# A change to a kernel

A Trainium2 kernel in raw Bass. Each change is traced through the code before it is run; then its result is given, and at the end why.

## The inputs

From the reference program:

~~~python
D_MODEL = 1024
BATCH = 1
SEQ = 1024
DEPTH = 1
D_MIX = D_MODEL
D_POOL = D_MIX // 4
POOL_WINDOWS = (2, 4, 8, 16)
N_POOL_GROUPS = len(POOL_WINDOWS)
POOL_GROUP = D_POOL // N_POOL_GROUPS
D_RWKV = D_MIX - D_POOL
HEAD_SIZE = 64
N_RWKV_HEADS = D_RWKV // HEAD_SIZE
D_DECAY_LORA = 64
D_AAA_LORA = 64
D_GATE_LORA = 128
D_RWKV_IN = 3 * D_RWKV + D_DECAY_LORA + D_AAA_LORA + D_GATE_LORA
D_IN = D_POOL + D_RWKV_IN
N_GROUPS = 4
EXPERTS_PER_GROUP = 8
N_EXPERTS = N_GROUPS * EXPERTS_PER_GROUP
TOP_K = 2
D_EXPERT = D_MODEL // 4
ROW_BLOCK = 128
LN_EPS = 1e-5
LNX_EPS = 64e-5
DEEPNORM_ALPHA = (2.0 * DEPTH) ** 0.25
DEEPNORM_BETA = (8.0 * DEPTH) ** -0.25
DEPTH_2 = 2
CTX_LEN = 256
GRID_W = 64
Q_BLOCK = 128
ROPE_THETA = 10000.0
NORM_EPS = 1e-6
N_MIXERS = 2
GQA_HEADS = 16
GQA_KV_HEADS = 4
GQA_GROUP = GQA_HEADS // GQA_KV_HEADS
GQA_HEAD_DIM = 64
GQA_WIDTH = GQA_HEADS * GQA_HEAD_DIM
GQA_KV_WIDTH = GQA_KV_HEADS * GQA_HEAD_DIM
GQA_CTX_COLS = 2 * GQA_KV_WIDTH
def setup_inputs(seed=0):
    out = dict(first_inputs(seed))
    for name, value in second_inputs(seed + 1).items():
        if name != "x":
            out[name + "_2"] = value
    return out
def setup_inputs(seed=0):
    import zlib
    import numpy as np
    out = dict(_drawn_inputs(seed))
    spreads = {}
    factors = {'w_up': 3.086,
     'a0': 4.536,
     'k_k': 4.469,
     'k_a': 3.454,
     'lnx_b': 8.0,
     'ln1_b': 3.837,
     'router_group_b': 7.924,
     'router_expert_b': 8.0,
     'ln2_b': 5.457,
     'ctx_2': 8.0,
     'c_ctx_2': 3.705,
     'l0_b_mod_2': 8.0,
     'l0_norm_2': 8.0,
     'l0_q_norm_2': 8.0,
     'l0_k_norm_2': 8.0,
     'l1_b_mod_2': 8.0,
     'l1_norm_2': 8.0,
     'l1_kv_a_norm_2': 8.0,
     'l1_q_a_norm_2': 8.0,
     'l1_w_q_b_2': 4.369,
     'l1_q_norm_2': 8.0,
     'l1_k_nope_norm_2': 8.0,
     'l1_k_rope_norm_2': 8.0}
    for name, (base, spread) in spreads.items():
        noise = np.random.default_rng([zlib.crc32(name.encode()), seed]).standard_normal(out[name].shape)
        drawn = base * np.exp(spread * noise) if base else spread * noise
        out[name] = __import__('jax').numpy.asarray(drawn.astype(out[name].dtype))
    for name, factor in factors.items():
        out[name] = (out[name] * factor).astype(out[name].dtype)
    return out
~~~

## The kernel

This version passes the check below. Parts that the changes do not touch are left out, as marked.

~~~python
import itertools
import math
from contextlib import ExitStack
import numpy as np
import concourse.bass as bass
from concourse import mybir
F32 = mybir.dt.float32
I32 = mybir.dt.int32
U32 = mybir.dt.uint32
ALU = mybir.AluOpType
ACT = mybir.ActivationFunctionType
AX = mybir.AxisListType.X
P = 128
S = 1024
# ... lines 15 to 59 left out
def rope_tables():
    out = []
    for rot in (64, 32):
        rows = S // 64
        row = np.repeat(np.arange(rows, dtype=np.float32), 64)
        col = np.tile(np.arange(64, dtype=np.float32), rows)
# ... lines 66 to 74 left out
        out.append(np.concatenate([np.cos(ang), sn], axis=-1).astype(np.float32))
# ... lines 76 to 79 left out
    def up(self, by=1):
        self.n += by
        return self.sem, by
# ... lines 83 to 86 left out
class Unit:
    def __init__(self, e):
        self.e, self.known = e, {}
    def wait_ge(self, sem, value):
        if value > 0 and self.known.get(id(sem), 0) < value:
            self.known[id(sem)] = value
            self.e.wait_ge(sem, value)
# ... lines 94 to 99 left out
        self.ps = ctx.enter_context(nc.psum_tensor("ps", [P, 4096], F32))
        self.free = [FREE] * 8
# ... lines 102 to 109 left out
    def bank(self, i, n=512):
        return self.ps[:, 512 * i:512 * i + n]
# ... lines 112 to 115 left out
        self.free = [FREE] * 8
def walk(order, *engines):
    for step in order:
        for engine in engines:
# ... lines 120 to 145 left out
def mixers(k, a, dr, c_tok):
# ... lines 147 to 188 left out
    at = k.f(at_o, 16 * 384).rearrange("p (u s t) -> p u s t", u=16, s=3)
# ... lines 190 to 203 left out
    G = [k.f(sm_o + 256, 128), k.f(sm_o + 384, 128)]
# ... lines 205 to 214 left out
    turned, projected, summed, product = k.flags("turned", "projected", "summed", "product")
# ... lines 216 to 223 left out
    free = k.free
# ... lines 225 to 306 left out
    def pe_program(kind, *x):
# ... lines 308 to 364 left out
        elif kind == "tail_turn":
            f, n = x
            src, ready = ((bT, t["bT"]), (kT, t["kT"]), (vT, t["vT"]))[n // 2]
            b = 4 + n % 2
            pe.wait_ge(*ready)
# ... lines 370 to 516 left out
    def act_program(kind, *x):
# ... lines 518 to 523 left out
        elif kind == "shift":
# ... lines 525 to 531 left out
            for half in range(2):
                act.wait_ge(*t["proj", half])
                act.e.activation(raw[:, 1 + 512 * half:513 + 512 * half], k.bank(6 + half), ACT.Copy)
                act.e.activation(dst[:, half_of(half)], k.bank(6 + half), ACT.Copy, scale=om[:, m:m + 1]).then_inc(*evac_a.up())
# ... lines 536 to 550 left out
        elif kind == "lora_mm":
# ... lines 552 to 556 left out
            act.e.activation(T[1][:, half_of(half)], k.bank(5), ACT.Sigmoid, bias=pc[:, 26 + f:27 + f]).then_inc(*act_out.up())
# ... lines 558 to 562 left out
        elif kind == "kk_rsqrt":
# ... lines 564 to 566 left out
            act.e.activation(T[3], T[3], ACT.Exp, scale=-0.5).then_inc(*act_out.up())
            t["kkr"] = act_out.at
        elif kind == "decay_p":
            fc = fcs[x[0] % 2]
            act.wait_ge(*t["fcp"])
            act.e.activation(fc[:, 16:24], fc[:, 8:16], ACT.Exp, scale=-CDEC).then_inc(*act_out.up())
            t["fc", x[0]] = act_out.at
        elif kind == "exps":
            act.wait_ge(*t["ctr"])
            act.e.activation(T[0], T[0], ACT.Exp, scale=-CDEC).then_inc(*act_out.up())
            t["ex"] = act_out.at
            act.wait_ge(*t["kn"])
            act.e.activation(T[3], T[4], ACT.Exp, scale=-CDEC).then_inc(*act_out.up())
            t["ep"] = act_out.at
            act.e.activation(T[4], T[4], ACT.Exp, scale=CDEC).then_inc(*act_out.up())
# ... lines 582 to 603 left out
        elif kind == "merge_a":
            g, lv = x
            if lv:
                act.wait_ge(*t["mm", g])
                act.e.activation(by_head(Ms, g), M_(g), ACT.Copy).then_inc(*masked.up())
                t["M free", g] = t["Ms", g] = masked.at
        elif kind == "join_a":
            g, = x
            act.wait_ge(*t["mm", g])
# ... lines 613 to 632 left out
        elif kind == "fin_exp":
            f, half = x
            act.wait_ge(*t["lnd", half])
            act.e.activation(fsq[:, half_of(half)], fsq[:, half_of(half)], ACT.Exp, scale=-0.5).then_inc(*act_out.up())
            t["rstd", half] = act_out.at
    def dve_program(kind, *x):
# ... lines 639 to 788 left out
        elif kind == "merge_a":
            g, lv = x
            lu = slice(8 * g, 8 * g + 8)
            if lv == 0:
                dve.wait_ge(*t["mm", g])
# ... lines 794 to 962 left out
    ahead.last = t["fin"]
# ... lines 964 to 983 left out
class Modulation:
# ... lines 985 to 988 left out
        self.bias = [k.f(o + 8192 + 512 * j, 512) for j in range(2)]
# ... lines 990 to 1014 left out
    def act_fetch(self, i):
        s, js = i % 2, slice(512 * (i % 6), 512 * (i % 6) + 512)
        wv = self.a[f"l{i // 6}_w_mod_2"].rearrange("(p k) n -> p k n", k=8)
        if i >= 2:
            self.k.act.wait_ge(*self.t["mm", i - 2])
        self.k.act.e.dma_start(self.wm[s], wv[:, :, js]).then_inc(*self.w_in[s].up(16))
        self.t["w", i] = self.w_in[s].at
    def act_fetch_bias(self, i):
# ... lines 1023 to 1025 left out
        self.k.act.e.dma_start(self.bias[s][0:2, :], self.a[f"l{i // 6}_b_mod_2"][js].partition_broadcast(2)).then_inc(*self.b_in[s].up(16))
        self.t["b", i] = self.b_in[s].at
    def pe_product(self, i, bank):
# ... lines 1029 to 1036 left out
        self.t["mm", i] = self.made.at
    def act_gather(self, i, bank):
        act, s = self.k.act, i % 2
        act.wait_ge(*self.t["mm", i])
# ... lines 1041 to 1048 left out
    def dve_add(self, i, bank):
# ... lines 1050 to 1052 left out
        dve.e.tensor_tensor(self.row[s][0:2, :], self.k.bank(bank)[0:2, :], self.bias[s][0:2, :], ALU.add).then_inc(*self.added.up())
# ... lines 1054 to 1059 left out
class Ahead:
# ... lines 1061 to 1073 left out
    def bank(self, n, half):
        return 6 + half if n == 2 else 2 * (n % 2) + half
# ... lines 1076 to 1099 left out
    def fetch_norm(self):
        for dst, name in zip(self.gb, ("ln1_g", "ln1_b")):
            self.k.sp.e.dma_start(dst, self.a[name][0].partition_broadcast(P)).then_inc(*self.norm_in.up(16))
        self.t["norm"] = self.norm_in.at
def out_and_norm(k, a, dr, c_tok, ahead):
# ... lines 1105 to 1108 left out
    free = k.free
# ... lines 1110 to 1112 left out
    done, turned, dve_out, pool_out, evac_a, evac_v = k.flags("product", "turned", "dve_out", "pool_out", "evac_a", "evac_v")
# ... lines 1114 to 1118 left out
    def rows(n):
        return [("sum", n, 0), ("sum", n, 1), ("norm", n), ("scale", n)]
    def routed(n):
        return [("turn", n), ("route", n)]
# ... lines 1123 to 1126 left out
    order += product(6) + rows(6) + [("turn", 5)]
    order += product(7)[:2] + [("sum", 7, 0)] + product(7)[2:] + [("sum", 7, 1), ("norm", 7), ("scale", 7), ("route", 5)] + routed(6) + routed(7)
    made = []
    def pe_program(kind, *x):
        if kind == "product":
            n, half, part = x
            for kk in range(max(4 * part, 0 if n > 2 else 7), 4 * part + 4):
                if kk == 7:
                    pe.wait_ge(*ahead.last)
                ins = ahead.pe_product(n, half, kk)
            if part == 1:
                ins.then_inc(*done.up())
                t["mm", n, half] = done.at
        elif kind == "turn":
            n = x[0]
            pe.wait_ge(*t["h", n])
            for h in range(2):
# ... lines 1144 to 1148 left out
                t["turn", h] = turned.at
            t["hturn", n % 2] = turned.at
        elif kind == "route":
# ... lines 1152 to 1157 left out
            ins.then_inc(*done.up())
            t["logits"] = t["hT", n % 2] = done.at
    def act_program(kind, *x):
        if kind == "turn":
# ... lines 1162 to 1164 left out
            for h in range(2):
                act.wait_ge(*t["turn", h])
                act.e.activation(hT[n % 2][:, 4 * h:4 * h + 4, :], k.bank(4 + h).rearrange("p (j t) -> p j t", j=4), ACT.Copy).then_inc(*evac_a.up())
                free[4 + h] = t["hTready"] = evac_a.at
        elif kind == "modulation":
            made.append(Modulation(k, a, dr, (ahead.scanned, ahead.last)))
    def dve_program(kind, *x):
        if kind == "sum":
# ... lines 1173 to 1179 left out
            dve.wait_ge(*t["mm", n, half])
            dve.e.scalar_tensor_tensor(out=hr[s][:, hs], in0=xr[s][:, hs], scalar=ALPHA, in1=k.bank(ahead.bank(n, half)), op0=ALU.mult, op1=ALU.add).then_inc(*evac_v.up())
            free[ahead.bank(n, half)] = t["sum"] = evac_v.at
        elif kind == "norm":
            t["rstd"] = layer_norm_stats(k, hr[x[0] % 2], small[x[0] % 2], [t["sum"]])
        elif kind == "scale":
# ... lines 1186 to 1204 left out
    def pool_program(kind, *x):
        if kind == "scale" and x[0] < NT - 1:
# ... lines 1207 to 1211 left out
    def sp_program(kind, *x):
        if kind == "sum" and x[1] == 1 and x[0] + 2 < NT:
            sp.wait_ge(*t["sum"])
            ahead.fetch_x(x[0] + 2)
        elif kind == "scale":
# ... lines 1217 to 1222 left out
def experts(k, a, dr, c_tok, mod, keys):
# ... lines 1224 to 1241 left out
    free = k.free
# ... lines 1243 to 1247 left out
    smal = [k.f(take(32), 32) for _ in range(2)]
    later = take(4096)
    gb = [k.f(take(1024), 1024) for _ in range(2)]
    si = [k.f(take(256), 256) for _ in range(2)]
    hT = [k.f(take(256), 256).rearrange("p (k t) -> p k t", k=2) for _ in range(2)]
    assert o <= O_WG, o
    NW, NX = 4, 3
    o = O_WG
    xb = [k.f(take(1024), 1024) for _ in range(2)] + [gb[0]]
    gw = [k.f(take(2048), 2048) for _ in range(3)]
    assert o == O_KV, o
    gw, uw, dw = gw + [k.f(take(2048), 2048)], [k.f(take(2048), 2048)], [k.f(take(2048), 2048)]
    uw, dw = [k.f(take(2048), 2048) for _ in range(3)] + uw, [k.f(take(2048), 2048) for _ in range(3)] + dw
# ... lines 1261 to 1291 left out
    place = k.f(later + 2048, 2048).rearrange("p (c b) -> p c b", c=16)
# ... lines 1293 to 1302 left out
    def act_exp(x, ready):
        act.wait_ge(*ready)
# ... lines 1305 to 1314 left out
    def dve_one_hots(ohg, ohs):
        for OHk, oh in zip(OH, ohs):
# ... lines 1317 to 1336 left out
    def pe_counts(ready):
        flat = OHs.rearrange("p n e -> p (n e)")
        pe.wait_ge(*ready)
# ... lines 1340 to 1384 left out
    def dve_row_hots():
# ... lines 1386 to 1401 left out
        dve.e.tensor_tensor(place, bc(pc, 2, 128), bc(k.f(C_IP, 128), 1, 16), ALU.is_equal).then_inc(*route_v.up())
        return route_v.at
    def pe_rows(ready):
        pe.wait_ge(*ready)
        pe.wait_ge(*free[2])
        for c in range(16):
            ins = pe.e.matmul(k.bank(2)[:, 0:NBLK], place[:, c, :], block[:, c, :], start=c == 0, stop=c == 15)
# ... lines 1409 to 1455 left out
    turned, product, evac_v, evac_a, hidden = k.flags("turned", "product", "evac_v", "evac_a", "masked")
# ... lines 1457 to 1478 left out
    order = [("turn", 0)]
    for b in range(NBLK + 1):
        if b < NBLK:
            order.append(("gate", b))
        if b:
            order.append(("hid", b - 1))
        if b == NBLK:
            order.append(("ahead", 5))
        if b < NBLK:
            if b + 1 < NBLK:
                order.append(("turn", b + 1))
            order.append(("up", b))
        if b:
            order.append(("down", b - 1))
# ... lines 1493 to 1501 left out
    def pe_program(kind, b):
# ... lines 1503 to 1505 left out
        elif kind == "turn":
            pe.wait_ge(*t["xb", b])
            for h in range(2):
# ... lines 1509 to 1512 left out
                t["turn", h] = t["xfree", b % NX] = turned.at
        elif kind in ("gate", "up"):
# ... lines 1515 to 1541 left out
    def act_program(kind, b):
# ... lines 1543 to 1548 left out
        elif kind == "turn":
            act.wait_ge(*t["turn", 1])
# ... lines 1551 to 1568 left out
    def dve_program(kind, b):
# ... lines 1570 to 1572 left out
        elif kind == "turn":
            dve.wait_ge(*t["turn", 0])
# ... lines 1575 to 1587 left out
    def pool_program(kind, b):
        if kind == "ahead":
            keys.pool_ahead(b)
        elif kind == "turn" and b + NX < NBLK:
# ... lines 1592 to 1608 left out
    done = [t["wfree", w] for w in range(NW)] + [t["y", 0], t["y", 1]]
    ys = [(xb[0], xb[1])] + [(x[:, 0:1024], x[:, 1024:2048]) for x in gw[0:3]]
    return Combine(k, a, dr, desti, wt2, t_wt, [k.f(later + 1024 * i, 1024) for i in range(4)], gb, ys, smal, done)
class Combine:
    def __init__(self, k, a, dr, desti, wt2, t_wt, hx, gb, ys, small, done):
        self.k, self.a, self.dr, self.desti, self.wt2, self.t_wt = k, a, dr, desti, wt2, t_wt
        self.hx, self.gb, self.ys, self.small, self.done = hx, gb, ys, small, done
# ... lines 1616 to 1620 left out
        self.norm_in, self.weighed, self.step, self.rooted = k.flags("lora_in", "y_scaled", "dve_out", "pool_out")
# ... lines 1622 to 1624 left out
    def sp_norm(self):
        for tok in self.done:
            self.k.sp.wait_ge(*tok)
        for dst, name in zip(self.gb, ("ln2_g", "ln2_b")):
# ... lines 1629 to 1635 left out
    def pool_rows(self, n):
        pool, s = self.k.pool, n % 4
        for tok in self.done:
# ... lines 1639 to 1645 left out
    def act_weigh(self, n):
# ... lines 1647 to 1649 left out
        act.e.activation(y1, y1, ACT.Copy, scale=self.wt2[:, 0, n:n + 1]).then_inc(*self.weighed.up())
        self.t["y1", n] = self.weighed.at
    def dve_weigh(self, n):
# ... lines 1653 to 1656 left out
        dve.e.scalar_tensor_tensor(out=y1, in0=y2, scalar=self.wt2[:, 1, n:n + 1], in1=y1, op0=ALU.mult, op1=ALU.add).then_inc(*self.step.up())
        dve.wait_ge(*self.step.at)
        dve.wait_ge(*self.t["h_in", n])
        dve.e.scalar_tensor_tensor(out=self.hx[s], in0=self.hx[s], scalar=ALPHA, in1=y1, op0=ALU.mult, op1=ALU.add).then_inc(*self.step.up())
        self.t["y", s] = self.step.at
    def dve_stats(self, n):
# ... lines 1663 to 1665 left out
        dve.e.bn_stats(small[:, 6:12], h[:, 512:1024]).then_inc(*self.step.up())
        dve.wait_ge(*self.step.at)
        dve.e.bn_aggr(small[:, 12:14], small[:, 0:12]).then_inc(*self.step.up())
        dve.wait_ge(*self.step.at)
        dve.e.tensor_scalar(small[:, 14:15], small[:, 13:14], 1e-5, None, ALU.add).then_inc(*self.step.up())
        self.t["var", n] = self.step.at
# ... lines 1672 to 1676 left out
    def dve_norm(self, n):
        dve, h, small = self.k.dve, self.hx[n % 4], self.small[n % 2]
        dve.wait_ge(*self.norm_in.at)
        dve.e.scalar_tensor_tensor(out=h, in0=h, scalar=small[:, 12:13], in1=self.gb[0], op0=ALU.subtract, op1=ALU.mult).then_inc(*self.step.up())
        dve.wait_ge(*self.step.at)
        dve.wait_ge(*self.t["rstd", n])
        dve.e.scalar_tensor_tensor(out=h, in0=h, scalar=small[:, 14:15], in1=self.gb[1], op0=ALU.mult, op1=ALU.add).then_inc(*self.step.up())
        self.t["x1", n % 4] = self.t["normed", n] = self.step.at
# ... lines 1685 to 1690 left out
NTT = CTX + NT
def slots(steps):
    for s in steps:
# ... lines 1694 to 1696 left out
def rest(n):
    return itertools.repeat(None, n)
def dve_inv_rms(k, rs, ss, scale, flag):
    k.dve.e.tensor_scalar(rs, ss, scale, 1e-6, ALU.mult, ALU.add).then_inc(*flag.up())
def pool_root(k, rs, flag):
    k.pool.e.tensor_tensor(rs, rs, k.f(C_NH, rs.shape[1]), ALU.pow).then_inc(*flag.up())
class Columns:
    def __init__(self, k, a, dr, l, cols, nw):
        self.k, self.a, self.dr, self.l, self.cols, self.nw = k, a, dr, l, cols, nw
    def load(self, unit, ready=()):
        k, l, col_in = self.k, self.l, self.k.flag("cc_in")
        for tok in ready:
            unit.wait_ge(*tok)
        unit.e.dma_start(self.nw, self.a[f"l{l}_norm_2"].rearrange("(p k) -> p k", k=8)).then_inc(*col_in.up(16))
        for s in range(2):
            for q in range(2):
                unit.e.dma_start(self.cols[s][:, q, :], self.dr["mod"][l, s, D - D * q:2 * D - D * q].rearrange("(p k) -> p k", k=8)).then_inc(*col_in.up(16))
        self.loaded = col_in.at
    def dve_scale(self):
        k, step = self.k, self.k.flag("dve_out")
        k.dve.wait_ge(*self.loaded)
        for s in range(2):
            k.dve.e.tensor_scalar(self.cols[s][:, 0, :], self.cols[s][:, 0, :], 1.0, None, ALU.add).then_inc(*step.up())
            k.dve.wait_ge(*step.at)
            k.dve.e.tensor_tensor(self.cols[s][:, 0, :], self.cols[s][:, 0, :], self.nw, ALU.mult).then_inc(*step.up())
        self.ready = step.at
class Feed:
    def __init__(self, k, srcs, xbuf, junk, small, hTs, columns, banks):
        self.k, self.srcs, self.x, self.junk, self.small = k, srcs, xbuf, junk, small
        self.hTs, self.columns, self.banks = hTs, columns, banks
        self.x_free = [FREE] * len(xbuf)
        self.h_free = [FREE] * len(hTs)
        self.junk_free = FREE
        self.loads = self.turns = 0
        self.slot, self.t, self.place, self.row, self.own_banks = {}, {}, {}, {}, {}
        self.x_in = k.flags("x_in0", "x_in1")
        self.squared, self.mean, self.root, self.divided, self.turned, self.out_v, self.out_a = k.flags(
            "f_squared", "f_mean", "f_root", "f_divided", "f_turned", "f_out_v", "f_out_a")
    def take(self, key, row, ready):
        self.slot[key] = self.loads % 2
        self.loads += 1
        self.row[key], self.t["x", key] = row, ready
# ... lines 1739 to 1767 left out
    def bank(self, key, h):
        banks = self.own_banks.get(key, self.banks)
        return banks[h % len(banks)]
    def pe_turn(self, key, h):
        k, s = self.k, self.slot[key]
        if h == 0:
            self.place[key] = self.turns % len(self.hTs)
# ... lines 1775 to 1780 left out
        ins.then_inc(*self.turned.up())
        self.t["turn", h] = self.x_free[s] = self.turned.at
    def dve_turn(self, key, side):
        k, b, col, p = self.k, self.bank(key, 0), self.columns.cols[side], self.place[key]
        k.dve.wait_ge(*self.t["turn", 0])
        k.dve.wait_ge(*self.h_free[p])
        k.dve.wait_ge(*self.columns.ready)
        for j in range(4):
# ... lines 1789 to 1794 stand in the diff
        k.act.wait_ge(*self.h_free[p])
        k.act.wait_ge(*self.columns.ready)
        for j in range(4 * h, 4 * h + 4):
            ins = k.act.e.activation(self.hTs[p][:, j, :], k.bank(b)[:, 128 * (j % 4):128 * (j % 4) + 128], ACT.Identity, scale=col[:, 0, j:j + 1], bias=col[:, 1, j:j + 1])
        ins.then_inc(*self.out_a.up())
        k.free[b] = self.t["va"[h], key] = self.out_a.at
def pool_rotate(k, x, tmp, sin, H, R, flag):
    x5 = x.rearrange("p h (a b c) -> p h a b c", a=2, b=2)
    t5 = tmp.rearrange("p h (a b c) -> p h a b c", a=2, b=2)
# ... lines 1804 to 1807 left out
class Pairs:
# ... lines 1809 to 1818 left out
    def cols(self, g, b):
# ... lines 1820 to 1837 left out
    def act_exp(self, g, b):
# ... lines 1839 to 1841 left out
        act.e.activation(self.Pb[g % 2][:, self.cols(g, b)], self.k.ps[:, self.cols(g, b)], ACT.Exp, bias=self.mx[:, i:i + 1], scale=-1.0,
# ... lines 1843 to 1855 left out
    def pe_turn(self, g, u, other=False):
        k, nk, bank = self.k, self.pairs[g][2], self.turn_bank(u, other)
# ... lines 1858 to 1863 left out
        self.t["turn"] = self.p_free[g % 2] = self.turned.at
    def act_turn(self, g, u, other=False):
        k, xs, bank = self.k, self.part(g, u), self.turn_bank(u, other)
        k.act.wait_ge(*self.t["turn"])
        k.act.wait_ge(*self.pt_free)
        k.act.e.activation(self.PT[:, xs[0]:xs[-1] + 1, :], k.bank(bank)[:, 0:128 * len(xs)].rearrange("p (j t) -> p j t", j=len(xs)), ACT.Copy).then_inc(*self.pt_a.up())
        self.t["pt_a"] = self.pt_a.at
        self.turned_out(bank, self.pt_a.at)
    def dve_turn(self, g, u, other=False):
        k, xs, bank = self.k, self.part(g, u), self.turn_bank(u, other)
        k.dve.wait_ge(*self.t["turn"])
        k.dve.wait_ge(*self.pt_free)
        k.dve.e.tensor_copy(self.PT[:, xs[0]:xs[-1] + 1, :], k.bank(bank)[:, 0:128 * len(xs)].rearrange("p (j t) -> p j t", j=len(xs))).then_inc(*self.pt_v.up())
        self.t["pt_v"] = self.pt_v.at
        self.turned_out(bank, self.pt_v.at)
    def pe_weigh(self, g, values):
# ... lines 1880 to 1882 left out
        k.pe.wait_ge(*self.t.get("pt_a", FREE))
        k.pe.wait_ge(*self.t.get("pt_v", FREE))
# ... lines 1885 to 1890 left out
class Keys:
    def __init__(self, k, a, dr):
# ... lines 1893 to 1899 left out
        self.hT, self.ogT = (new(1024).rearrange("p (k t) -> p k t", k=8) for _ in range(2))
# ... lines 1901 to 1905 left out
        self.qb, self.tmp, self.qT, self.OT = (new(1024) for _ in range(4))
        self.Pb = [new(2560), new(2560)]
        self.wkv = k.f(o - 4096, 4096).rearrange("p (k n) -> p k n", k=8)
        cols = [new(16).rearrange("p (q k) -> p q k", q=2) for _ in range(2)]
        self.qn, self.kn = new(64), new(64)
        self.rs, self.ss, self.mx, self.rsum, self.rin = (new(16) for _ in range(5))
        small = [new(1), new(1)]
        self.columns = Columns(k, a, dr, 0, cols, new(8))
# ... lines 1914 to 1921 left out
        self.feed = Feed(k, self.srcs, self.xb, self.jk, small, [self.hT, self.ogT], self.columns, (4, 5))
        self.kv_in, self.row_in = k.flags("wo_in0", "par_in")
        self.feed.own_banks[0] = (7, 1)
    def sp_ahead(self, j, routed, dead):
        sp, a = self.k.sp, self.a
        if j == 0:
            self.columns.load(sp, routed)
# ... lines 1929 to 1941 left out
    def act_ahead(self, j):
# ... lines 1943 to 1945 left out
        elif j == 5:
            self.feed.act_turn(0, 1)
    def dve_ahead(self, j):
        if j == 3:
            self.columns.dve_scale()
# ... lines 1951 to 1955 left out
        elif j == 5:
            self.feed.dve_turn(0, 1)
# ... lines 1958 to 1961 left out
def gqa(k, a, dr, c_tok, keys, comb, mod, m, ahead):
    pe, act, dve, pool, sp = k.pe, k.act, k.dve, k.pool, k.sp
    free = k.free
    ident = k.f(C_ID, 128)
    feed, wkv, kT, V, Pb, gates, rope = keys.feed, keys.wkv, keys.kT, keys.V, keys.Pb, keys.gates, keys.rope
# ... lines 1967 to 1979 left out
    product, turned, normed, evac_v, evac_a, rooted, squared = k.flags(
        "product", "turned", "dve_out", "evac_v", "evac_a", "pool_out", "act_out")
# ... lines 1982 to 1985 left out
    def side(n):
        return 1 if n < CTX else 0
# ... lines 1988 to 1991 left out
    def keys_order(rounds):
        for m in rounds:
# ... lines 1994 to 2025 left out
            if 0 < m < NTT:
                yield ("turn", m)
            if m == NTT - 1:
                yield ("turn", 0)
# ... lines 2030 to 2055 left out
    def pe_keys(kind, i=None):
        if kind == "turn":
            feed.pe_turn(i, 0)
            feed.pe_turn(i, 1)
        elif kind == "kv":
            p = feed.place[i]
# ... lines 2062 to 2064 left out
            for kk in range(8):
                if kk == 4:
                    pe.wait_ge(*feed.t["a", i])
                ins = pe.e.matmul(k.bank(i % 2), feed.hTs[p][:, kk, :], wkv[:, kk, :], start=kk == 0, stop=kk == 7)
            ins.then_inc(*product.up())
            t["kv"] = feed.h_free[p] = product.at
# ... lines 2071 to 2081 left out
    def act_keys(kind, i=None):
# ... lines 2083 to 2097 left out
        elif kind == "turn":
            for h in range(1 if i < CTX else 0, 2):
                feed.act_turn(i, side(i), h)
# ... lines 2101 to 2112 left out
    def dve_keys(kind, i=None):
        if kind == "turn" and i < CTX:
            feed.dve_turn(i, side(i))
# ... lines 2116 to 2155 left out
    def pool_keys(kind, i=None):
# ... lines 2157 to 2170 left out
    def sp_keys(kind, i=None):
# ... lines 2172 to 2186 left out
        elif kind == "weights" and i in (7, 8):
            j = i - 7
            sp.wait_ge(*mod.t["mm", 10 + j])
# ... lines 2190 to 2202 left out
    feed.own_banks[0] = (7, 2)
    walk(keys_order(range(NTT)), pe_keys, act_keys, dve_keys, pool_keys, sp_keys)
    feed.banks = (5,)
    feed.junk = tmp
# ... lines 2207 to 2214 left out
    def query_slots(n):
        out = [[("turnh", n, 0)], [], [("turne", n, 0), ("turnh", n, 1)], [], [("turne", n, 1)]] if n else []
        for half in range(2):
            for kk in range(8):
                out.append([("mmq", n, half, kk)])
            out.append([("qe", n, half)])
        return out
    def gate_slots(n):
        out = []
        for half in range(2):
            out += [[("mmg", n, half, kk)] for kk in range(8)] + [[("ge", n, half)]]
        out[1].append(("qsquare", n))
        out[3].append(("qsum", n))
        out[5].append(("qscale", n))
        out[6].append(("qnorm", n))
        if n >= CTX:
            out[12].append(("qcos", n))
            out[13].append(("qadd", n))
        return out
    def out_slots(n):
        out = []
        for half in range(2):
            out += [[("mmo", n, half, kk)] for kk in range(8)] + [[("oe", n, half)]]
        out[-1].append(("store", n))
# ... lines 2239 to 2241 left out
    def joined(*lists):
        out = []
        for steps in lists:
            if out:
                out[-1] = out[-1] + steps[0]
                out += steps[1:]
            else:
                out += steps
        return out
    def latent_slots():
        hold = [("hold",)]
        steps = [[("fetch",)], hold, hold, hold, [("square", 0), ("square", 1)], [("columns",)] + hold, [("mean", 0), ("mean", 1)], hold,
                 [("divide", 0), ("divide", 1)], hold, [("turnh", (0, 0))], [("turne", (0, 0)), ("turnh", (0, 1))],
                 [("turne", (0, 1)), ("load", 2), ("fetch2",), ("turnh", (1, 0))], [("turne", (1, 0)), ("turnh", (1, 1))], [("turne", (1, 1))]]
        return [[("lat",) + x for x in slot] for slot in steps]
    def window(n):
        turn1, turn0 = [[("qturn", n, 1)], [], [("qTe", n, 1)]], [[("qturn", n + 1, 0)], [], [("qTe", n + 1, 0)]]
        if n + 1 == NTT:
            o = out_slots(n - 1)
            for place, name in ((4, "square"), (7, "mean"), (10, "divide")):
                o[place].append(("lat", name, 2))
            out = joined(turn1, latent_slots(), gate_turns(n - 1), o)
        elif n == 0:
            out = joined(turn1, query_slots(n + 1), gate_slots(n + 1), turn0)
        else:
            q, o = query_slots(n + 1), out_slots(n - 1)
            out = joined(turn1, q[:14], gate_turns(n - 1), q[14:], gate_slots(n + 1), o[:9], turn0, o[9:])
        if n + 2 < NTT:
            out[0].append(("load", n + 2))
            for place, name in ((-16 if n else -9, "square"), (-13 if n else -6, "mean"), (-9 if n else -3, "divide")):
# ... lines 2272 to 2289 stand in the diff
        return out
    def places(g):
        return max(st.parts(g), 2) if g >= 0 else 2
    def exp_at(g, b):
        return 1 + b if places(g) > 2 else 0
    def everything():
        G = len(st.pairs)
        yield from (("late",) + x for x in keys_order((NTT,)))
        for i, slot in enumerate(joined(query_slots(0), gate_slots(0), [[("qturn", 0, 0)], [("qTe", 0, 0)]])):
            if i == 8:
                yield from (("late",) + x for x in keys_order((NTT + 1,)))
                yield ("keys_end",)
            yield from slot
        todo, place = [], 0
        for g in range(-1, G + 1):
# ... lines 2305 to 2311 stand in the diff
                if (g - 1) % 4 == 3:
                    yield ("consume", st.pairs[g - 1][0], (g - 1) // 4 % 2, g - 1)
            if g < G:
                for u in range(places(g)):
                    if g >= 0 and u < st.parts(g):
                        yield ("pturn", g, u, n + 1 == NTT and place >= len(todo))
                    if place < len(todo):
                        yield from todo[place]
                    place += 1
# ... lines 2321 to 2336 left out
    def pe_product(lhs, w, half, kk, ready):
        for tok in ready:
            pe.wait_ge(*tok)
        pe.wait_ge(*free[5])
        ins = pe.e.matmul(k.bank(5), lhs[:, kk, :], w[:, kk, 512 * half:512 * half + 512], start=kk == 0, stop=kk == 7)
        if kk == 7:
            ins.then_inc(*product.up())
            t["mm"] = product.at
# ... lines 2345 to 2361 left out
    def pe_program(kind, *x):
        if kind == "late":
            pe_keys(*x)
        elif kind == "lat":
            if x[0] == "fetch":
                m.t["dead"], m.feed.junk_free = t["mm"], t["q", NTT - 1]
                m.feed.x_free, m.feed.h_free = feed.x_free, [t["mm"], t["qb"]]
# ... lines 2369 to 2374 left out
        elif kind == "keys_end":
            feed.hTs, feed.h_free = [hT], feed.h_free[0:1]
            st.p_free = [product.at, product.at]
            t["keys_end"] = (normed.at, evac_v.at, evac_a.at, feed.out_v.at, feed.out_a.at, mod.gathered.at, mod.added.at)
# ... lines 2379 to 2386 left out
            aa = st.pairs[x[0]][1] // 4
            st.pe_weigh(x[0], lambda c, b: V[:, c, 128 * aa + 64 * b:128 * aa + 64 * b + 64])
        elif kind == "qturn":
            n, aa = x
            pe.wait_ge(*t["q", n])
            pe.wait_ge(*free[5])
            for j in range(4):
                ins = pe.e.transpose(k.bank(5)[:, 128 * j:128 * j + 128], qb[:, 512 * aa + 128 * j:512 * aa + 128 * j + 128], ident)
# ... lines 2395 to 2400 stand in the diff
            pe_product(hT, wq, half, kk, (q_in.at, feed.t["v", n], feed.t["a", n]))
        elif kind == "mmg":
            n, half, kk = x
            pe_product(hT, wg, half, kk, (g_in.at,))
            feed.h_free[0] = t["mm"]
        elif kind == "gT":
            n, h = x
            pe.wait_ge(*t["gate/sum", n, h])
# ... lines 2409 to 2414 left out
        elif kind == "mmo":
            n, half, kk = x
            pe_product(ogT, wo, half, kk, (o_in.at, t["gTe"]))
            t["ogT"] = t["mm"]
    def act_program(kind, *x):
# ... lines 2420 to 2424 left out
            st.act_exp(*x)
        elif kind == "pturn" and x[1] < 2:
            st.act_turn(*x)
        elif kind == "consume":
            n, h, g = x
            act.wait_ge(*st.t["pv", g])
            act.wait_ge(*t["OT", h])
            act.e.activation(OT[:, 4 * h:4 * h + 4, :], k.bank(7).rearrange("p (j t) -> p j t", j=4), ACT.Copy).then_inc(*evac_a.up())
# ... lines 2433 to 2440 stand in the diff
            act.e.activation(t3, q3, ACT.Square).then_inc(*squared.up())
            t["qsq"] = squared.at
        elif kind == "silu":
            n = x[0]
            act.wait_ge(*t["ge"])
            act.e.activation(gs[n % 2], gs[n % 2], ACT.Silu).then_inc(*gated.up())
            t["gate", n] = gated.at
    def dve_program(kind, *x):
# ... lines 2449 to 2456 left out
        elif kind == "pturn" and x[1] > 1:
            st.dve_turn(*x)
        elif kind == "consume":
# ... lines 2460 to 2462 left out
            t["1/sum"] = normed.at
# ... lines 2464 to 2470 left out
        elif kind == "qTe":
            n, aa = x
            dve.wait_ge(*t["qturn"])
            last = 8 * n - 1 if aa else 8 * n - 5
            if last >= 0:
                dve.wait_ge(*st.t["scored", last])
            dve.e.tensor_copy(qT[:, aa, :, :], k.bank(5).rearrange("p (j t) -> p j t", j=4)).then_inc(*evac_v.up())
            t["qT", n, aa] = free[5] = evac_v.at
        elif kind == "mean":
# ... lines 2480 to 2487 stand in the diff
            dve.wait_ge(*t["qb"])
            dve.e.tensor_copy(q3[:, 8 * half:8 * half + 8, :].rearrange("p (j b) d -> p b j d", b=2),
                              k.bank(5).rearrange("p (b j d) -> p b j d", b=2, j=4)).then_inc(*evac_v.up())
            t["qe"] = free[5] = evac_v.at
        elif kind == "ge":
            n, half = x
            dve.wait_ge(*t["mm"])
            dve.wait_ge(*t["gs", n % 2])
# ... lines 2496 to 2524 left out
        elif kind == "oe":
            n, half = x
            hs = slice(512 * half, 512 * half + 512)
            dve.wait_ge(*t["mm"])
# ... lines 2529 to 2531 left out
            dve.e.tensor_tensor(tmp[:, hs], k.bank(5), gates[side(n)][:, hs], ALU.mult).then_inc(*evac_v.up())
            t["oe"] = free[5] = evac_v.at
    def pool_program(kind, *x):
# ... lines 2535 to 2538 left out
        elif kind == "consume":
            n, h, g = x
            v = gs[n % 2][:, 512 * h:512 * h + 512].rearrange("p (i d) -> p i d", i=8)
            pool.wait_ge(*t["1/sum"])
            pool.wait_ge(*t["gate", n])
            pool.e.tensor_tensor(v, v, bc(rin[:, 8 * h:8 * h + 8], 2, 64), ALU.mult).then_inc(*rooted.up())
            t["gate/sum", n, h] = rooted.at
# ... lines 2546 to 2555 left out
        elif kind == "store":
# ... lines 2557 to 2559 left out
            feed.junk_free = t["sum"] = rooted.at
    def sp_program(kind, *x):
# ... lines 2562 to 2572 left out
        elif kind == "store":
            sp.wait_ge(*t["sum"])
# ... lines 2575 to 2577 left out
class Latent:
    def __init__(self, k, a, dr):
        self.k = k
        def at(o, n, p=P):
# ... lines 2582 to 2620 left out
        cols = [at(o + 80 + 16 * i, 16).rearrange("p (q k) -> p q k", q=2) for i in range(2)]
        self.columns = Columns(k, a, dr, 1, cols, at(o + 112, 8))
# ... lines 2623 to 2625 left out
        self.feed = Feed(k, [ctxv[0], ctxv[1]] + self.x2v, xb, self.early, [at(o + 120, 1), at(o + 121, 1)],
                         [h.rearrange("p (k t) -> p k t", k=8) for h in (hT, hT2)], self.columns, (5,))
# ... lines 2628 to 2639 left out
def latents(k, a, dr, m, mod):
    pe, act, dve, pool, sp = k.pe, k.act, k.dve, k.pool, k.sp
    free = k.free
    ident = k.f(C_ID, 128)
    feed, columns, G, kvaT, qaT, qk, tmp = m.feed, m.columns, m.G, m.kvaT, m.qaT, m.qk, m.early
# ... lines 2645 to 2647 left out
    product, turned, normed, evac_v, evac_a, rooted, squared = k.flags(
        "product", "turned", "dve_out", "evac_v", "evac_a", "pool_out", "act_out")
# ... lines 2650 to 2653 left out
    def side(n):
        return 1 if n < CTX else 0
    def one(x):
        return x.rearrange("p (h d) -> p h d", h=1)
    def order(i):
# ... lines 2659 to 2664 left out
        if i and i + 1 < NTT:
            yield ("turn", i + 1)
# ... lines 2667 to 2675 left out
    def pe_latents(kind, i=None):
        if kind == "turn":
# ... lines 2678 to 2681 left out
        elif kind == "kv":
            p = feed.place[i]
            hx = feed.hTs[p]
# ... lines 2685 to 2691 left out
            t["kvp"] = feed.h_free[p] = product.at
        elif kind == "qa":
            p = feed.place[i]
            hx = feed.hTs[p]
# ... lines 2696 to 2700 left out
            t["qap"] = feed.h_free[p] = product.at
        elif kind == "gate":
            p = feed.place[i]
            hx = feed.hTs[p]
# ... lines 2705 to 2711 left out
            t["gp"] = feed.h_free[p] = product.at
# ... lines 2713 to 2727 left out
    def act_latents(kind, i=None):
        if kind == "square":
            feed.act_square(i)
        elif kind == "turn":
            feed.act_turn(i, side(i))
        elif kind == "turne" and i[1]:
            feed.act_turn(i[0], side(i[0]))
# ... lines 2735 to 2759 left out
    def dve_latents(kind, i=None):
        if kind == "columns":
            columns.dve_scale()
# ... lines 2763 to 2766 left out
        elif kind == "turn":
            feed.dve_turn(i, side(i))
        elif kind == "turne" and not i[1]:
            feed.dve_turn(i[0], side(i[0]))
# ... lines 2771 to 2820 left out
    def pool_latents(kind, i=None):
        if kind == "mean":
            feed.pool_root(i)
        elif kind in ("kvsquare", "krsquare", "qasquare"):
# ... lines 2825 to 2832 left out
    def sp_latents(kind, i=None):
# ... lines 2834 to 2837 left out
        elif kind == "fetch":
# ... lines 2839 to 2843 left out
            columns.load(sp)
# ... lines 2845 to 2860 left out
def mla(k, a, dr, out, m, programs):
    pe, act, dve, pool, sp = k.pe, k.act, k.dve, k.pool, k.sp
    free = k.free
    ident = k.f(C_ID, 128)
    feed, t, G, kvaT, qaT, qk, tmp, kr, rope = m.feed, m.t, m.G, m.kvaT, m.qaT, m.qk, m.tmp, m.kr, m.rope
# ... lines 2866 to 2868 left out
    product, turned, normed, evac_v, evac_a, rooted, squared = k.flags(
        "product", "turned", "dve_out", "evac_v", "evac_a", "pool_out", "act_out")
# ... lines 2871 to 2873 left out
    end1 = [product.at, turned.at, feed.turned.at, normed.at, evac_v.at, evac_a.at, gated.at, feed.out_v.at, feed.out_a.at, feed.squared.at]
# ... lines 2875 to 2912 left out
    def keys(hh):
        bg = itertools.chain(last_gate(0) if hh else (), queries(hh, 0))
        for c in range(NTT):
# ... lines 2916 to 2925 left out
            for _ in range(3):
# ... lines 2927 to 2933 left out
    def pe_program(kind, *x):
# ... lines 2935 to 2989 left out
        elif kind == "gT":
            hh, n = x
            pe.wait_ge(*t["gate/sum", n])
# ... lines 2993 to 2998 left out
    def pe_score(st, g, b, x):
        n, p, _ = st.pairs[g]
# ... lines 3001 to 3005 left out
        elif (b, x) in ((0, 0), (0, 1)):
# ... lines 3007 to 3011 left out
        ins = pe.e.matmul(k.ps[:, 1280 * b + lo:1280 * b + hi], qT[0:96, h, :], kT[:, h, lo:hi], start=True, stop=True, skip_group_check=True)
# ... lines 3013 to 3015 left out
    def act_program(kind, *x):
# ... lines 3017 to 3048 left out
        elif kind == "pturn" and x[1] in (1, 2, 3):
            t["st"].act_turn(*x)
# ... lines 3051 to 3068 left out
    def dve_program(kind, *x):
# ... lines 3070 to 3133 left out
        elif kind == "pturn" and x[1] in (0, 4):
            t["st"].dve_turn(*x)
        elif kind == "consume":
# ... lines 3137 to 3140 left out
            t["1/sum"] = normed.at
# ... lines 3142 to 3148 left out
    def pool_program(kind, *x):
# ... lines 3150 to 3171 left out
        elif kind == "consume":
            hh, n, g = x
            v = G[:, n, 512 * hh:512 * hh + 512].rearrange("p (i d) -> p i d", i=8)
            pool.wait_ge(*t["1/sum"])
            pool.wait_ge(*t["G"])
            pool.e.tensor_tensor(v, v, bc(rin[:, 8 * (n % 2):8 * (n % 2) + 8], 2, 64), ALU.mult).then_inc(*rooted.up())
            t["gate/sum", n] = rooted.at
# ... lines 3179 to 3189 left out
    def window(hh, n):
        at = {(0, 0): [("qturn", hh, n, 1)], (0, 1): [("qTe", hh, n, 1)]}
        if n + 1 < NT:
            at[0, 7] = [("mmq", hh, n + 1, 0, kk) for kk in range(3)]
            at[1, 0] = [("qe", hh, n + 1, 0)]
            at[1, 2] = [("mmq", hh, n + 1, 1, 0)]
            at[1, 7] = [("mmq", hh, n + 1, 1, 1), ("mmq", hh, n + 1, 1, 2), ("qe", hh, n + 1, 1)]
            at[2, 0] = [("qsquare", n + 1)]
            at[2, 3] = [("qsum", n + 1)]
            at[2, 7] = [("qscale", n + 1), ("qnorm", n + 1)]
            at[3, 2] = [("qadd", hh, n + 1)]
            at[3, 6] = [("qturn", hh, n + 1, 0)]
            at[3, 7] = [("qTe", hh, n + 1, 0)]
        if n:
            at[2, 1] = [("gT", hh, n - 1)]
            at[2, 2] = [("gTe", hh, n - 1)]
        return at
    def attention(hh):
        st = t["st"]
        for g in range(-1, len(st.pairs)):
            more = g + 1 < len(st.pairs)
            at = {}
            if more:
                n, r, _ = st.pairs[g + 1]
                at = window(hh, n)
            for u in range(6):
# ... lines 3216 to 3219 left out
                if more:
# ... lines 3221 to 3223 left out
                    yield from at.get((r, u), ())
            if more:
                yield ("exp", g + 1, 1)
                yield from at.get((r, 6), ())
# ... lines 3228 to 3231 left out
            if more:
                yield from at.get((r, 7), ())
# ... lines 3234 to 3244 left out
        free[0] = free[1] = free[2] = free[3] = free[4] = st.t["exp", 4 * NT - 1, 1]
        free[6], free[7] = st.free6, st.free7
# ... lines 3247 to 3254 left out
    def pe_out(kind, i):
        if kind == "gT":
            pe_program(kind, 1, i)
        elif kind == "tile":
# ... lines 3259 to 3262 left out
            for half in range(2):
# ... lines 3264 to 3267 left out
                t["mm", half] = product.at
    def dve_out(kind, i):
        if kind == "gTe":
            dve_program(kind, 1, i)
        elif kind == "tile":
            s = i % 2
            dve.wait_ge(*gates_in.at)
            for half in range(2):
                hs = slice(512 * half, 512 * half + 512)
                dve.wait_ge(*t["out", s])
                dve.wait_ge(*t["mm", half])
# ... lines 3279 to 3287 left out
    def sp_out(kind, i):
        if kind == "tile":
            s = i % 2
            for half in range(2):
                hs = slice(512 * half, 512 * half + 512)
                sp.wait_ge(*t["sum", half])
# ... lines 3294 to 3346 left out
~~~

## The check

Each version is built for the chip and then run in the instruction-level simulator with its race detector on. The run must end, and the outputs must be finite and agree with the reference within bounds. A version can fail by a data race, a semaphore race, a deadlock, NaN or inf, wrong values, a read of memory that it has not written, or a refusal by the build. The simulator fills memory that was never written with NaN and refuses most reads of bytes that still belong to an earlier tile.

## Change 1, to the kernel above

~~~diff
--- before.py
+++ after.py
@@ -1789,6 +1789,24 @@
             ins = k.dve.e.tensor_scalar(self.hTs[p][:, j, :], k.bank(b)[:, 128 * j:128 * j + 128], col[:, 0, j:j + 1], col[:, 1, j:j + 1], ALU.mult, ALU.add)
         ins.then_inc(*self.out_v.up())
         k.free[b] = self.t["v", key] = self.out_v.at
+    def dve_turn_part(self, key, side, h):
+        k, b, col, p = self.k, self.bank(key, h), self.columns.cols[side], self.place[key]
+        k.dve.wait_ge(*self.t["turn", h])
+        k.dve.wait_ge(*self.h_free[p])
+        k.dve.wait_ge(*self.columns.ready)
+        for j in (4 * h, 4 * h + 1):
+            ins = k.dve.e.tensor_scalar(self.hTs[p][:, j, :], k.bank(b)[:, 128 * (j % 4):128 * (j % 4) + 128], col[:, 0, j:j + 1], col[:, 1, j:j + 1], ALU.mult, ALU.add)
+        ins.then_inc(*self.out_v.up())
+        self.t["v", key] = self.t["v half", h] = self.out_v.at
+    def act_turn_part(self, key, side, h):
+        k, b, col, p = self.k, self.bank(key, h), self.columns.cols[side], self.place[key]
+        k.act.wait_ge(*self.t["turn", h])
+        k.act.wait_ge(*self.h_free[p])
+        k.act.wait_ge(*self.columns.ready)
+        for j in (4 * h + 2, 4 * h + 3):
+            ins = k.act.e.activation(self.hTs[p][:, j, :], k.bank(b)[:, 128 * (j % 4):128 * (j % 4) + 128], ACT.Identity, scale=col[:, 0, j:j + 1], bias=col[:, 1, j:j + 1])
+        ins.then_inc(*self.out_a.up())
+        k.free[b] = self.t["a", key] = self.out_a.at
     def act_turn(self, key, side, h=1):
         k, b, col, p = self.k, self.bank(key, h), self.columns.cols[side], self.place[key]
         k.act.wait_ge(*self.t["turn", h])
@@ -2272,18 +2290,31 @@
                 out[place].append((name, n + 2))
         return out
     cost = dict(mmq=0.9, mmg=0.9, mmo=0.9, turnh=0.55, qturn=0.5, gT=0.5)
-    def dealt(todo, count):
+    def dealt(todo, count, bursts):
         steps = [s for slot in todo for s in slot]
         kinds = [s[1] if s[0] == "lat" else s[0] for s in steps]
-        total = sum(cost.get(x, 0.0) for x in kinds)
-        out, place, last, done = [[] for _ in range(count)], 0, -1, 0.0
-        for step, kind in zip(steps, kinds):
+        takes = [kind in cost and not (kind[:2] == "mm" and step[3]) for step, kind in zip(steps, kinds)]
+        total, done, begins, sizes = sum(cost.get(x, 0.0) for x in kinds), 0.0, [], []
+        for kind, first in zip(kinds, takes):
+            if first:
+                at = done / total * count
+                near = min(bursts, key=lambda x: abs(x - at))
+                at = near if abs(near - at) <= 1.5 else at
+                begins.append(max(at, begins[-1] + 1) if begins else at)
+                sizes.append(0.0)
+            if kind in cost:
+                done += cost[kind]
+                sizes[-1] += cost[kind]
+        begins.append(max(count, begins[-1] + 1))
+        out, place, last, group, done = [[] for _ in range(count)], 0, -1, -1, 0.0
+        for step, kind, first in zip(steps, kinds, takes):
             if kind == "hold":
                 place = min(place + 1, count - 1)
             elif kind in cost:
-                place = max(place, int(done / total * count))
-                if place == last and not (kind[:2] == "mm" and step[3]):
-                    place = min(place + 1, count - 1)
+                if first:
+                    group, done = group + 1, 0.0
+                at = begins[group] + done / sizes[group] * (begins[group + 1] - begins[group])
+                place = min(max(place, int(at), last + 1 if first else 0), count - 1)
                 last = place
                 done += cost[kind]
             out[place].append(step)
@@ -2305,7 +2336,8 @@
             if g + 1 < G:
                 n, p, _ = st.pairs[g + 1]
                 if p == 0:
-                    todo, place = dealt(window(n), sum(places(x) for x in range(g, g + 8)) if n + 1 < NTT else 26), 0
+                    starts = list(itertools.accumulate((places(x) for x in range(g, g + 8)), initial=0))
+                    todo, place = dealt(window(n), starts[-1] if n + 1 < NTT else 26, starts), 0
                 yield ("score", g + 1)
             if g > 0:
                 yield ("weigh", g - 1)
@@ -2395,6 +2427,8 @@
             ins.then_inc(*turned.up())
             t["qturn"] = t["qb"] = turned.at
         elif kind == "turnh":
+            if x[1]:
+                pe.wait_ge(*feed.t["v half", 0])
             feed.pe_turn(*x)
         elif kind == "mmq":
             n, half, kk = x
@@ -2433,8 +2467,8 @@
             st.free7 = t["O", n, h] = evac_a.at
         elif kind == "square":
             feed.act_square(*x)
-        elif kind == "turne" and x[1]:
-            feed.act_turn(x[0], side(x[0]))
+        elif kind == "turne":
+            feed.act_turn_part(x[0], side(x[0]), x[1])
         elif kind == "qsquare":
             act.wait_ge(*t["qe"])
             act.wait_ge(*feed.junk_free)
@@ -2480,8 +2514,8 @@
             feed.dve_mean(*x)
         elif kind == "divide":
             feed.dve_divide(*x)
-        elif kind == "turne" and not x[1]:
-            feed.dve_turn(x[0], side(x[0]))
+        elif kind == "turne":
+            feed.dve_turn_part(x[0], side(x[0]), x[1])
         elif kind == "qe":
             n, half = x
             dve.wait_ge(*t["mm"])
~~~

### Trace

1. The diff, in order.
- `Feed.dve_turn_part` is new: chunks `4h, 4h+1` of `hTs[p]`, from the bank of `(key, h)`, increments `out_v`, sets `t["v", key]` and `t["v half", h]`, and does not set `k.free[b]`.
- `Feed.act_turn_part` is new: chunks `4h+2, 4h+3`, increments `out_a`, sets `k.free[b]` and `t["a", key]`.
- `dealt` gets `bursts` and places groups of PE work at new places.
- The caller passes `starts`.
- `pe_program` `turnh` with half 1 waits `feed.t["v half", 0]`.
- ACT and DVE `turne` call the parts for both halves.

2. Coverage of `hT`. Half 0: DVE writes chunks 0, 1 and ACT writes 2, 3. Half 1: DVE writes 4, 5 and ACT writes 6, 7. All eight are written once. Source columns for j = 6 are `128 * 2`, which is 256 to 383, the third transpose of that half. The DVE and ACT operands keep the forms of `dve_turn` and `act_turn`, with fp32 PSUM in, SBUF out and `[P,1]` scalars. No space is added.

3. Do the readers of `hT` wait for both writers? `mmq` waits `feed.t["v", n], feed.t["a", n]`. After `turne (n,1)` both names hold the half 1 counts. Since `out_v` and `out_a` each rise on one engine, those counts cover half 0 too. `mmg` follows `mmq` on PE. The overwrite of `hT` is guarded on both engines by `self.h_free[p]`, which is the last `mmg` product. Closed.

4. Can PE overwrite bank 5 while DVE still reads? `feed.banks = (5,)` and only key 0 has its own banks in the printed lines, so both halves of tiles 1 to 9 use bank 5. `free[5]` after half 0 names only ACT. `turnh (n,1)` adds `pe.wait_ge(*feed.t["v half", 0])`, set one step earlier. After half 1 the next bank 5 user in `query_slots` is `mmq (n,0,0)`, whose ready tuple includes the DVE token `t["v", n]` besides `free[5]`. The wait for `free[5]` inside `pe_turn` is in left-out lines; the old half 0 to half 1 handover rested on it as well. The PE write after reads is ordered against both readers.

5. Does another PE writer get into bank 5 between `turne (n,0)` and `turnh (n,1)`? `dealt` keeps list order, so no other product comes between them. `pturn` receives `other` true only when `n + 1 == NTT` and the list is used up, and that window has no plain `turnh`. `turn_bank` is left out. Nothing printed puts it on bank 5 here.

6. `dealt` by hand. In window(1) the costs are 0.5 + 1.1 + 14.4 + 1.0 + 14.4 + 14.4 + 0.5 = 46.3. If context pairs have two places, count is 16. First group: `qturn`, at 0, burst 0, begins 0, place 0, and `qTe` stays at 0. `turnh` 0: at 0.17, near 0, raised to 1. `turnh` 1: at 0.36, raised to 2. `mmq` half 0: at 0.55, raised to 3. The first `gT`: done is 8.8, at is 3.04, burst 4 is 0.96 away, so at becomes 4, and the begins rule keeps 4.

7. Is `gT` placed before its token exists? `gT (n-1, h)` reads `t["gate/sum", n-1, h]`. For h = 1 that is set by `consume` when g = 8n, after the places of g = 8n-1. So place must be at least `starts[1]`, 2 here; 4 satisfies it. For a long window of about 40 places, at is about 7.6, past a first burst of about 5, and snapping to that burst would still land after the consume, which is yielded before the first place of the next g. Closed.

8. Indices in `dealt`. Every window list begins with `qturn`, which is `first`, so `sizes[-1]` and `begins[group]` exist. The appended end makes `begins[group + 1]` exist for the last group. `step[3]` is touched only for kinds starting with "mm", which carry kk. In `window`, the cut `q[:14]` ends after `qe` of half 0 (5 + 8 + 1 slots), and `o[:9]` ends after `oe`, so no other group splits a product. Places are monotone and clamped to count - 1, so every step is emitted in list order.

9. Deadlock. Each new wait names a token recorded by an earlier step of the walk. `turnh (n,1)` follows `turne (n,0)`. No wait points forward in emission order, so no cycle arises. No DVE part waits on its ACT part or the reverse.

10. That last fact raises a question about bank 5. At `turne (n,0)`, DVE waits `self.t["turn", 0]`, `h_free[p]` and `columns.ready`. ACT waits exactly the same three. Then DVE reads `k.bank(5)[:, 0:256]` in two instructions and ACT reads `k.bank(5)[:, 256:512]` in two. Both start from the same transpose count, on all 128 partitions, and nothing orders one against the other.

11. Does disjoint column range close it? The Trainium skill's PSUM page says that two engines on one bank and one 32-partition quadrant at once raise `PSUM_COLLISION`, ScalarE read with VectorE read included, even at disjoint columns, and that colliding readers mostly get wrong data. Both reads span all four quadrants. The old code gave half 0 to DVE alone and half 1 to ACT alone, with `free[5]` and the next transposes between them. That separation is removed. The case repeats in both halves of tiles 1 to 9.

12. Might queue timing keep them apart? ACT may be busy with `act_exp` and DVE with copies, yet no semaphore enforces it, and 18 occasions make an overlap likely. Whether the detector counts two reads of one bank as a conflict is not shown by the printed lines. Under write-involved rules alone, steps 3 to 5 leave nothing open.

13. Forecast. Placement, tokens, coverage and write-after-read order hold. The only fault is the unordered pair of ACT and DVE reads of bank 5 at each `turne`, a bank conflict by the chip's rule. If it is not reported, the version should pass; the riskiest access is then the `turnh (n,1)` transpose, closed by `pe.wait_ge(*feed.t["v half", 0])`.

Verdict before the run: it fails with a data race (chance of passing: 45 in 100).

### Result

The version failed with a data race.

~~~text
PsumBankConflict: PSUM bank conflict (core 0): Activation READ(ps) and the earlier DVE READ(ps) both use PSUM bank 5, partitions 0-31, and nothing orders them: the earlier instruction is DVE instruction #1175 and engine Activation is only synchronized with DVE instructions through #1173.
Prior Instruction I-13973 : DVE TensorScalarPtr out=[dt.float32@sb_set+21860:[[53000, 128], [1, 128]]] in=[dt.float32@ps_set+2688:[[4096, 128], [1, 128]], dt.float32@sb_set+42229:[[53000, 128], [1, 1]], dt.float32@sb_set+42237:[[53000, 128], [1, 1]]] op0=AluOpType.mult reverse0=False op1=AluOpType.add reverse1=False apply_transpose=False is_tensor_scalar_addr=False is_scalar_tensor_tensor=False is_tensor_tensor_scan=False negate_second_output=False  update:S[f_out_v]++1
Current Instruction I-13969 : ACT Activation wait:S[product]>=568 out=[dt.float32@sb_set+21988:[[53000, 128], [1, 128]]] in=[dt.float32@ps_set+2816:[[4096, 128], [1, 128]], dt.float32@sb_set+42238:[[53000, 128], [1, 1]], dt.float32@sb_set+42230:[[53000, 128], [1, 1]], 0] func=ActivationFunctionType.Identity 
~~~

## Trying a fix

Steps 10 and 11 found it: ACT I-13969 reads bank 5 from column 256, DVE I-13973 columns 128 to 255, unordered. A repair can order one part after the other. ACT's lower instruction number shows it is emitted first, so DVE can name its fresh token `t["a", key]`.

~~~diff
--- before.py
+++ after.py
@@ -1793,4 +1793,5 @@
         k, b, col, p = self.k, self.bank(key, h), self.columns.cols[side], self.place[key]
         k.dve.wait_ge(*self.t["turn", h])
+        k.dve.wait_ge(*self.t["a", key])
         k.dve.wait_ge(*self.h_free[p])
         k.dve.wait_ge(*self.columns.ready)
~~~

DVE now starts its two chunks only after both ACT reads of the same half, in both halves of every such tile. The later PE writes keep their waits for both engines: `v half` before the second half, and the `v` and `a` tokens before `mmq`. ACT does not wait for the DVE part of the same step, so no cycle arises. The remaining risk is a fault of the new `dealt` placement that the conflict hid. Chance of passing: 86 in 100.

The patched version passed the check.

The run confirms that ordering the DVE reads after ACT's cures the fault in the simulator; the patched version was not run on a chip. The call that walks these steps is left out; the pass bears out that ACT's part is emitted before DVE's, since otherwise `t["a", key]` would have named an earlier count and left the reads of that half unordered. The patch keeps the split and the new `dealt`, but gives up the overlap of the two parts within a half. `free[5]` still names ACT alone although DVE now reads last, so the `v half` wait and `mmq`'s wait for `t["v", n]` still carry the DVE side.

## Why change 1 failed

The deciding rule is in the Trainium skill's PSUM page: any two engines on one bank and quadrant must be ordered, two reads included. Before the change DVE alone read half 0 and ACT alone half 1, with the next transposes between; likely `free[5]`, through the left-out wait in `pe_turn`, kept them apart. On a chip overlapping reads raise `PSUM_COLLISION` and mostly return wrong data.

The trace in hindsight. Steps 10 and 11 decided it, and they hold. Step 12 left open whether the detector counts two reads; the message settles that it does.

The patched version keeps the new `dealt` and the `v half` wait, so its pass supports steps 6 to 9 in the simulator, without testing either alone. Steps 4 and 5 leaned on left-out lines of `pe_turn` and on the left-out `turn_bank`, step 6 on an assumed 16 places and the left-out `gate_turns`, and step 7 on a guessed 40 places.

To carry over. When two of TensorE, ACT and DVE use one PSUM bank and quadrant, as when an evacuation is split between ACT and DVE, check that semaphores order their accesses, two reads included, directly or through a chain; disjoint columns and a shared producer wait do not.
